# A change to a kernel

A Trainium2 kernel in Tile. Each change is traced through the code before it is run; then its result is given, and at the end why.

## The inputs

From the reference program:

~~~python
D_MODEL = 1024
BATCH = 1
SEQ = 512
DEPTH = 1
GRID_W = 64
CTX_LEN = 256
H_RET = 4
RET_DK = 128
RET_DV = 128
RET_W = H_RET * RET_DV
H_GDN = 4
GDN_DK = 128
GDN_DV = 128
GDN_W = H_GDN * GDN_DV
SHORT_CONV = 3
CHUNK = 128
ROPE_BASE = 10000.0
N_STATE = 2 * RET_W + 2 * GDN_W + 4 * H_GDN
N_QUERY = 2 * RET_W + 2 * GDN_W + 2 * D_MODEL
N_IN = N_STATE + N_QUERY
N_EXPERTS = 64
TOP_K = 8
N_GROUPS = 8
TOPK_GROUPS = 4
D_EXPERT = 256
D_SHARED = 256
ROUTED_SCALE = 2.5
EXPERT_BLOCK = 128
EPS = 1e-6
D_MIX = D_MODEL
CONV_CH = D_MIX // 2
CONV_WIDTH = 31
N_HEADS = 8
HEAD_DIM = (D_MIX - CONV_CH) // N_HEADS
ATTN_W = N_HEADS * HEAD_DIM
NA_ROWS = 8
NA_COLS = 16
QB_W = 16
KB_W = 32
N_EXPERTS_2 = 16
D_EXPERT_2 = 2048
EC_FACTOR = 2
N_MOD = 6
NEG_INF = -1e30
W_IN_COLS = 2 * CONV_CH + 3 * ATTN_W
_drawn_inputs = setup_inputs
def setup_inputs(seed=0):
    out = dict(first_inputs(seed))
    for name, value in second_inputs(seed + 1).items():
        if name != "x":
            out[name + "_2"] = value
    return out
def setup_inputs(seed=0):
    import zlib
    import numpy as np
    out = dict(_drawn_inputs(seed))
    spreads = {}
    factors = {'norm_mix_post': 3.65,
     'norm_ffn_post': 5.486,
     'ret_gn_w': 4.362,
     'gdn_norm_w': 4.1,
     'ctx_2': 3.268,
     'b_mod_2': 4.5,
     'norm_mix_g_2': 8.0,
     'conv_b_2': 8.0,
     'conv_ln_g_2': 8.0,
     'conv_ln_b_2': 8.0,
     'rpb_2': 8.0,
     'norm_ffn_g_2': 8.0}
    for name, (base, spread) in spreads.items():
        noise = np.random.default_rng([zlib.crc32(name.encode()), seed]).standard_normal(out[name].shape)
        drawn = base * np.exp(spread * noise) if base else spread * noise
        out[name] = jnp.asarray(drawn.astype(out[name].dtype))
    for name, factor in factors.items():
        out[name] = (out[name] * factor).astype(out[name].dtype)
    return out
~~~

## The kernel

This version passes the check below. Parts that the changes do not touch are left out, as marked.

~~~python
import itertools
from contextlib import ExitStack
from types import SimpleNamespace
import numpy as np
import concourse.bass as bass
import concourse.tile as tile
from concourse import mybir
from concourse._compat import with_exitstack
F32 = mybir.dt.float32
F32R = mybir.dt.float32r
BF = mybir.dt.bfloat16
I32 = mybir.dt.int32
U32 = mybir.dt.uint32
AF = mybir.ActivationFunctionType
OP = mybir.AluOpType
AX = mybir.AxisListType
PSUM = bass.MemoryType.PSUM
DRAM = bass.MemoryType.DRAM
P = 128
D = 1024
ND = 8
NX = 512
NC_ = 256
NT = 768
EPS = 1e-6
DK = 128
RSQ_DK = DK ** -0.5
NE, FE, CAP, XB = 64, 256, 128, 96
FIRST = 4
# ... lines 30 to 35 stand in the diff
O_NM = O_POS + 8
O_LS8 = O_NM + 4 * 32
O_TOK = O_LS8 + 64
O_ROOM = O_TOK + 4
O_END = O_ROOM + 64
O_COS, O_SIN, O_DF, O_DB = 0, 4 * 64, 4 * 64 + 4 * 128, 4 * 64 + 5 * 128
def make_consts():
    p = np.arange(128)[:, None]
    f = np.arange(128)[None, :]
    sq = np.zeros((N_SQ, 128, 128), np.float32)
    sq[C_ID] = p == f
    sq[C_UI] = p <= f
    sq[C_LI] = p >= f
    sq[C_US] = p < f
    sq[C_LS] = p > f
    sq[C_ONE] = 1.0
    sq[C_IOTA] = f + 0 * p
    tok = np.arange(NX)
    inv = (10000.0 ** (-np.arange(32, dtype=np.float32) / np.float32(32))).astype(np.float32)
    ang = np.concatenate([(tok // 64).astype(np.float32)[:, None] * inv,
                          (tok % 64).astype(np.float32)[:, None] * inv], axis=-1)
    cos = np.cos(ang).astype(np.float32).reshape(4, 128, 64).transpose(1, 0, 2).reshape(128, 256)
    sin = np.sin(ang).astype(np.float32)
    sin = np.concatenate([-sin, sin], axis=-1).reshape(4, 128, 128).transpose(1, 0, 2).reshape(128, 512)
# ... lines 60 to 67 left out
    pos[:, 6] = [NE - e + (FIRST - e) * 2 ** 17 if e < FIRST else NE - e for e in range(128)]
    room = np.broadcast_to(np.array(ROOM, np.float32), (128, NE))
    nm = np.zeros((128, 4, 32), np.float32)
    for n in range(4):
        b0 = min(max(16 * n - 8, 0), 32)
        for q in range(128):
# ... lines 74 to 76 left out
            for w in range(32):
                kc = b0 + w
                nm[q, n, w] = 0.0 if c0 <= kc < c0 + 16 else -1e30
    ls8 = np.broadcast_to(np.tril(np.ones((8, 8), np.float32), -1).reshape(1, 64), (128, 64))
    tok = i[:, None] + 128.0 * np.arange(4, dtype=np.float32)[None]
    kept = np.concatenate([sq.transpose(1, 0, 2).reshape(128, N_SQ * 128), pos, nm.reshape(128, 128), ls8, tok, room], axis=1)
    first = np.concatenate([cos, sin, np.maximum(f - p, 0), np.maximum(p - f, 0)], axis=1)
    return kept.astype(np.float32), first.astype(np.float32)
R_C, R_CC, R_GMIX, R_GFFN, R_CONV, R_RGN, R_GGN = 0, 8, 16, 24, 32, 68, 72
R_C2, R_CC2, R_GMIX2, R_GFFN2, R_CB2, R_LNG, R_LNB = 76, 84, 92, 100, 108, 112, 116
NE2, FE2, CAP2 = 16, 2048, 64
# ... lines 88 to 95 stand in the diff
    for _ in steps:
        for _ in range(n):
            yield
class K:
    def __init__(self, ctx, tc, a, out, dbg, stop):
        self.ctx, self.tc, self.a, self.out, self.dbg, self.stop = ctx, tc, a, out, dbg or {}, stop
        self.nc = tc.nc
        self.cp = ctx.enter_context(tc.tile_pool(name="cp", bufs=1))
        self.wp = ctx.enter_context(tc.tile_pool(name="wp", bufs=NW))
        self.up = ctx.enter_context(tc.tile_pool(name="up", bufs=1))
        self.pp = ctx.enter_context(tc.tile_pool(name="pp", bufs=8, space=PSUM))
        self.dp = ctx.enter_context(tc.tile_pool(name="dp", bufs=1, space=DRAM))
# ... lines 108 to 121 left out
    def ps(self, *shape):
        t = self.pp.tile([P, 512], F32, tag="b", name=self.nm("ps"))
        if not shape:
            return t
        return self.shaped(t[:, :int(np.prod(shape))], shape)
    def u(self, *shape, dt=F32, parts=P, name="u"):
        n = int(np.prod(shape))
        words = (n + 1) // 2 if dt == BF else n
        for tag, size, bufs in CLASSES:
            if words <= size:
                break
        else:
            raise ValueError(shape)
        t = self.up.tile([P, size * (2 if dt == BF else 1)], dt, tag=tag, bufs=bufs, name=self.nm(name))
        return self.shaped(t[:parts, :n], shape)
# ... lines 137 to 144 left out
    def wcols(self, name, c0, n):
        return self.wload(self.a[name][:, c0:c0 + n].rearrange("(k p) f -> p k f", p=P))
    def dump(self, name, ap, *idx):
        if name in self.dbg:
            d = self.dbg[name]
            self.nc.sync.dma_start(d[idx] if idx else d, ap)
    def rsqrt(self, x, n, name="rs"):
        nc = self.nc
        y, si, t = self.u(n, name=name), self.u(n, dt=I32, name="rqi"), self.u(n, name="rqu")
        nc.vector.tensor_scalar(si, x.bitcast(I32), 1, None, op0=OP.logical_shift_right)
        nc.vector.tensor_scalar(y.bitcast(I32), si, -1.0, float(0x5F3759DF), op0=OP.mult, op1=OP.add)
        nc.vector.tensor_mul(t, y, y)
        nc.vector.scalar_tensor_tensor(t, t, -0.5, x, op0=OP.mult, op1=OP.mult)
        nc.vector.scalar_tensor_tensor(y, t, 1.5, y, op0=OP.add, op1=OP.mult)
        nc.vector.tensor_mul(t, y, y)
        nc.vector.tensor_mul(t, t, x)
        c = self.u(n, name="rqc")
        nc.vector.tensor_scalar(c, t, 0.375, -1.25, op0=OP.mult, op1=OP.add)
        nc.vector.tensor_mul(c, c, t)
        nc.vector.scalar_tensor_tensor(y, c, 1.875, y, op0=OP.add, op1=OP.mult)
        return y
# ... lines 166 to 171 left out
    def three(l, r):
        n = range(len(l))
        return [(l[k][i], r[k][j]) for i, j in ((0, 0), (1, 0), (0, 1)) for k in n]
    def acc_mm(self, ps, pairs):
        n = len(pairs)
        for i, (l, r) in enumerate(pairs):
            self.nc.tensor.matmul(ps, l, r, start=(i == 0), stop=(i == n - 1))
    def transposes(self, ps, srcs, parts=P):
        for i, s in enumerate(srcs):
            self.nc.tensor.transpose(ps[:, i], s, self.ident[:parts, :parts])
    def start(self, *gens):
        self.chains += gens
    def wait(self, us):
        end = self.clock + us
        while self.clock < end:
            yield
    def tick(self):
        self.clock += 0.2
        for g in list(self.chains):
            if next(g, self) is self:
                self.chains.remove(g)
    def drain(self):
        while self.chains:
            self.tick()
    def dense(self, ps, pairs, every=2):
        n = len(pairs)
        for i, (l, r) in enumerate(pairs):
            self.nc.tensor.matmul(ps, l, r, start=(i == 0), stop=(i == n - 1))
            cols = max(int(np.prod(r.shape[1:])), 128) / 2400
            self.clock += cols if r.dtype == F32R else 4 * cols
            if i % every == every - 1:
                self.tick()
# ... lines 204 to 210 left out
    def setup(self):
# ... lines 212 to 215 left out
        self.cst = cp.tile([P, O_ROOM], F32, name="cst")
        nc.scalar.dma_start(self.cst, a["consts"][:, :O_ROOM])
        self.sq = lambda i: self.cst[:, i * 128:(i + 1) * 128]
        self.ident, self.ones = self.sq(C_ID), self.sq(C_ONE)
        self.pos = self.cst[:, O_POS:O_NM]
        pt = self.ps(2, P)
# ... lines 222 to 227 left out
        self.lg, self.alog, self.dtb = bc[:, 0:8], bc[:, 8:16], bc[:, 16:24]
# ... lines 229 to 234 left out
        nc.scalar.activation(e, src, AF.Exp, scale=-1.0)
# ... lines 236 to 240 left out
    def mod_part(self, w, b, cm, mcol, bk, pause):
        nc = self.nc
        brow, ps = self.u(512, name="brow"), self.ps()
        load = lambda k: self.wload(self.a[w][k * P:(k + 1) * P, bk * 2048:(bk + 1) * 2048])
        nxt = load(0)
        for k in range(ND):
            wt, nxt = nxt, load(k + 1) if k + 1 < ND else None
# ... lines 248 to 255 left out
        pt = self.ps(4, P)
# ... lines 257 to 274 left out
    def rms_stats(self, tiles):
        nc, n = self.nc, len(tiles)
        ss = self.u(n, name="ss")
        for t, x in enumerate(tiles):
            junk = self.u(D, name="junk")
# ... lines 280 to 282 left out
    def mod_cols(self, gcol, mcol, which_sc, r, tag):
        A = self.cp.tile([P, ND], F32, name="A" + tag)
# ... lines 285 to 287 left out
    def normed_T(self, tiles, A, B, name, perm=False):
        return self.feat_T(self.normed(tiles), A, B, name, perm)
    def normed(self, tiles):
        nc = self.nc
        rs = self.rms_stats(tiles)
# ... lines 293 to 326 left out
    def phase_a(self):
# ... lines 328 to 340 left out
        for i, _ in enumerate(self.mod_part("w_mod", 0, cm, mcol, 0, 3)):
# ... lines 342 to 347 left out
        self.drain()
# ... lines 349 to 360 left out
        gs = [SimpleNamespace(p=p, k=0, v=0, q=0, z=[]) for p in range(2)]
# ... lines 362 to 367 left out
        rs = [SimpleNamespace(p=p, z=[]) for p in range(2)]
# ... lines 369 to 387 left out
        tiles = [(2048, "a")]
# ... lines 389 to 403 left out
    def w_split(self, n, wait):
        for _ in range(wait):
# ... lines 406 to 417 left out
        for _ in self.w_split(n, 0):
# ... lines 419 to 424 left out
        ps = self.ps()[:, :n]
# ... lines 426 to 428 left out
        ps = self.ps()[:, :n]
# ... lines 430 to 442 left out
        pt = self.ps(6, 16)
# ... lines 444 to 447 left out
        be, la, g, gl, eg, egl, et, neg = [new(n) for n in ("be", "la", "g", "gl", "eg", "egl", "et", "neg")]
# ... lines 449 to 451 left out
        nc.vector.tensor_scalar(be, be, 1.0, None, op0=OP.add)
# ... lines 453 to 503 left out
        for ps, n in parts:
# ... lines 505 to 511 left out
        for t, (_, n) in zip(ts, parts):
# ... lines 513 to 521 left out
    def to_rows(self, ts, dsts, scale=1.0):
# ... lines 523 to 529 left out
        for pt, d in zip(pts, dsts):
            self.nc.scalar.activation(d, pt, AF.Copy, scale=scale)
    def unit_rows(self, dsts, scale):
        nc = self.nc
        ss = self.u(8, name="l2ss")
# ... lines 535 to 541 left out
        ss = ss[:, :c]
        nc.vector.tensor_scalar(ss, ss, 4.0 * EPS, None, op0=OP.add)
        rs = self.rsqrt(ss, c)
# ... lines 545 to 559 left out
        for pt, d in zip(pts, dsts):
# ... lines 561 to 651 left out
    def gdn_chain(self, g):
# ... lines 653 to 662 left out
        ss = self.u(8, name="oss")
# ... lines 664 to 667 left out
        rs = self.rsqrt(ss, 8)
# ... lines 669 to 671 left out
    def gdn_scan(self, g):
# ... lines 673 to 684 left out
        for step in range(6):
# ... lines 686 to 701 left out
            for i, (d, h) in enumerate(ch):
                n = n_(d)
                R = g.Rx[d][:, 4 * h + n] if n < 4 else g.Rc[d][:, 2 * h + n - 4]
# ... lines 705 to 769 left out
        ps = self.feat3(self.w_next()[0], self.hx, NX)
        t = self.u(NX, name="gsp")
        nc.scalar.activation(t, ps, AF.Tanh, scale=0.5)
        nc.gpsimd.dma_start(self.gsp[2 * dt_ + br], t)
    def gdn_inverse(self, g):
# ... lines 775 to 786 left out
        for _ in range(3):
# ... lines 788 to 803 left out
        def part(Ls, nI, d, b0, out):
            L = Ls[d]
            bs = slice(b0, b0 + nI)
            R, X = self.u(nI, P, name="R"), self.u(nI, 64, name="X")
# ... lines 808 to 876 left out
        live = []
# ... lines 878 to 915 left out
    def ret_feats(self, r):
# ... lines 917 to 922 left out
        for what, ts in (("k", 6), ("v", 6), ("q", 4)):
            w = self.w_next()
            for t in range(ts):
# ... lines 926 to 930 left out
                if what == "v" or t >= 4:
                    X, C = (r.Vx, r.Vc) if what == "v" else (r.Kx, r.Kc)
# ... lines 933 to 935 left out
    def ret_chain(self, r):
# ... lines 937 to 942 left out
        for h in range(2):
# ... lines 944 to 948 left out
            cur = [None, None]
# ... lines 950 to 997 left out
        st, mv, ve = self.u(8, 6, name="bst"), self.u(8, 2, name="bmv"), self.u(8, name="bve")
# ... lines 999 to 1004 left out
        rs = self.rsqrt(ve, 8)
# ... lines 1006 to 1010 left out
    def mix_out(self):
        nc = self.nc
        mT, parts = [self.u(2, NX, name="mT") for _ in range(4)], []
        raw = [[self.wrows(n, 256 * i, 2) for i in range(2)] for n in ("w_gdn_out", "w_ret_out")]
        for br in (1, 0):
# ... lines 1016 to 1019 left out
            ws, ys = [], []
# ... lines 1021 to 1041 left out
    def mix_rows(self):
# ... lines 1043 to 1048 left out
        A = self.mod_cols(self.col[:, R_GFFN:R_GFFN + 8], mcol, 4, 0, "f1")
        rows, self.Af = [G], A
        for cols, n in ((A, "Ar"), (mcol[:, 24:32, 0], "Br")):
            rows.append(self.bcast_row(cols, n))
            self.tick()
        return rows
    def square_split(self, raw, hf, wait):
        if hf == 0:
            self.wsq = [[], []]
        for w in raw:
            for _ in range(wait):
                yield
            hi, lo = self.split(w[:, :, hf * 512:hf * 512 + 512], (2, 512), self.nc.gpsimd, "wq")
            self.wsq[hf] += [(hi[:, j], lo[:, j]) for j in range(2)]
    def square_mm(self, x, raw, step):
        for hf in range(2):
            while len(self.wsq[hf]) < ND:
                self.tick()
            if hf == 0:
                self.start(self.square_split(raw, 1, 2))
            for t in range(4):
                ps = self.ps()
                self.dense(ps, self.three([[v[:, t * P:(t + 1) * P] for v in x[k]] for k in range(ND)], self.wsq[hf]), 6)
                step(t, hf, ps)
    def phase_b(self):
        nc, a, cp, mcol, mT = self.nc, self.a, self.cp, self.mcol, self.mT
        self.h2d = self.dp.tile([NX, D], F32, name="h2d")
        self.acc = self.dp.tile([NX, D], F32, name="acc")
        self.x1 = [self.u(D, name="xr") for _ in range(4)]
        for t in range(4):
# ... lines 1079 to 1148 stand in the diff
        wkv = [self.wcols("w_in_2", 1536 + 256 * i, 256) for i in range(2)]
        self.overflow()
        wkv += [self.wcols("w_in_2", 1536 + 256 * i, 256) for i in (2, 3)]
        ys = [self.u(D, name="moe") for _ in range(4)]
        for t in range(4):
            nc.sync.dma_start(ys[t], self.acc[t * P:(t + 1) * P])
            self.dump("moe1", ys[t], slice(t * P, t * P + P))
        self.x2 = self.x1
# ... lines 1157 to 1168 left out
        self.drain()
    def to_mixer(self, ys, G):
        nc, mcol = self.nc, self.mcol2
        st = []
        for p in range(2):
            ss = self.u(2, name="ss")
# ... lines 1175 to 1177 left out
        for p in range(2):
            nc.vector.tensor_scalar(st[p], st[p], 1.0 / D, EPS, op0=OP.mult, op1=OP.add)
            rs, ss = self.rsqrt(st[p], 2), self.u(2, name="ss")
            for i in range(2):
                y, x = ys[2 * p + i], self.x2[2 * p + i]
                nc.vector.scalar_tensor_tensor(y, y, rs[:, i:i + 1], G, op0=OP.mult, op1=OP.mult)
                (nc.vector if i else nc.gpsimd).tensor_add(x, x, y)
                self.dump("x2", x, slice((2 * p + i) * P, (2 * p + i) * P + P))
                nc.scalar.activation(self.u(D, name="junk"), x, AF.Square, accum_out=ss[:, i:i + 1])
            st[p] = ss
            yield
        for p in range(2):
            nc.vector.tensor_scalar(st[p], st[p], 1.0 / D, EPS, op0=OP.mult, op1=OP.add)
            rs = self.rsqrt(st[p], 2)
            for i in range(2):
                t = 2 * p + i
                if i:
                    nc.scalar.activation(ys[t], self.x2[t], AF.Copy, scale=rs[:, i:i + 1])
                else:
                    nc.vector.tensor_scalar(ys[t], self.x2[t], rs[:, i:i + 1], None, op0=OP.mult)
            yield
        while not self.kv_done:
            yield
        B, self.hp = mcol[:, 0:8, 0], []
        for k in range(ND):
            if k % 2 == 0:
                hi, lo = [self.u(2, NX, dt=F32R, name="hp" + c) for c in "hl"]
            pt, raw = self.ps(4, P), self.u(NX, name="hpr")
            self.transposes(pt, [x[:, k * P:(k + 1) * P] for x in ys])
            turned = lambda v: v.rearrange("p (m r c) -> p r m c", m=8, c=8)
            src = pt.rearrange("p t f -> p (t f)").rearrange("p (r m c) -> p r m c", m=8, c=8)
            nc.scalar.activation(turned(hi[:, k % 2]), src, AF.Identity, scale=self.A2x[:, k:k + 1], bias=B[:, k:k + 1])
# ... lines 1210 to 1216 stand in the diff
        v = self.u(1, name="fv")
        nc.vector.tensor_add(v, ss[:, 0:1], ss[:, 1:2])
        nc.vector.tensor_scalar(v, v, 1.0 / D, EPS, op0=OP.mult, op1=OP.add)
        rs = self.rsqrt(v, 1)
        for hf in range(2):
            h = slice(hf * 512, hf * 512 + 512)
# ... lines 1223 to 1230 stand in the diff
            if i == 0:
# ... lines 1232 to 1263 stand in the diff
        ss = self.u(n, name="ss")
        for t, x in enumerate(tiles):
            nc.scalar.activation(self.u(D, name="junk"), x, AF.Square, accum_out=ss[:, t:t + 1])
            yield
        nc.vector.tensor_scalar(ss, ss, 1.0 / D, EPS, op0=OP.mult, op1=OP.add)
        rs = self.rsqrt(ss, n)
        for t, x in enumerate(tiles):
            nc.vector.tensor_scalar(x, x, rs[:, t:t + 1], None, op0=OP.mult)
        for _ in range(wait):
            yield
        for k in range(ND):
# ... lines 1275 to 1278 left out
            nc.scalar.copy(bigs[-1][:, k % per], pt.rearrange("p t f -> p (t f)"))
            yield
    def route_setup(self):
        nc, cp, a = self.nc, self.cp, self.a
        self.wr = self.u(ND, NE, name="wr")
        nc.scalar.dma_start(self.wr, a["w_router"].rearrange("(k p) e -> p k e", p=P))
        shift = self.ps()[:, :NE]
        self.acc_mm(shift, [(self.mcol[:, 24 + k:25 + k, 0].to_broadcast([P, P]), self.wr[:, k]) for k in range(ND)])
        self.lsh = self.u(NE, name="lsh1")
        nc.scalar.copy(self.lsh, shift)
        nc.vector.tensor_mul(self.wr, self.wr, self.Af[:, :, None].to_broadcast([P, ND, NE]))
        self.rbias = self.u(NE, name="rbias")
        nc.scalar.dma_start(self.rbias, a["router_bias"].to_broadcast([P, NE]))
        mk = self.mk = self.u(2, P, dt=BF, name="mk")
        nc.vector.tensor_copy(mk[:, 0], self.sq(C_US))
        nc.vector.memset(mk[:, 1], 1.0)
        self.selb = self.u(4, NE, dt=BF, name="selb")
        self.pm, self.wts = self.u(4, NE, name="pm"), self.u(4, NE, name="wtsk")
        self.sconst = self.u(4, 3, dt=BF, name="sconst")
        nc.vector.tensor_copy(self.sconst[:, :, 0], self.pos[:, 5:6].to_broadcast([P, 4]))
        for t in range(4):
            nc.vector.memset(self.sconst[:, t, 1:2], float(P * t))
        nc.vector.memset(self.sconst[:, :, 2], 1.0)
        self.aux = self.u(4, NE, 3, dt=BF, name="aux")
        self.iota4 = self.sq(C_IOTA)[:, None, :].to_broadcast([P, 4, P])
# ... lines 1304 to 1356 stand in the diff
        nc.vector.tensor_sub(r, w, aux[:, :, :, 0])
        nc.vector.tensor_copy(aux[:, :, :, 1], r)
        nc.vector.tensor_sub(r, r, aux[:, :, :, 1])
        nc.vector.tensor_copy(aux[:, :, :, 2], r)
    def slot_mm(self, ps, G, aux):
        self.acc_mm(ps[:, 0:3], [(G[:, t], self.sconst[:, t]) for t in range(4)])
        self.acc_mm(ps[:, 3:6], [(G[:, t], aux[:, t]) for t in range(4)])
    def slot_cols(self, ps, n):
        nc = self.nc
        idx, f, w = self.u(n, dt=I32, name="sidx"), self.u(n, name="sf"), self.u(n, name="sw")
        c = self.u(n, 6, name="sc")
# ... lines 1368 to 1375 left out
        for _ in self.slots_steps(b0):
            self.clock += 1.0
    def slots_steps(self, b0):
        nc = self.nc
        pm, aux, c0 = (self.pm, self.aux, b0) if b0 < FIRST else (self.pms, self.auxs, b0 - FIRST)
        n = min(4, len(BLOCKS) - b0)
        bank, G = self.ps(), []
        ps = self.shaped(bank[:, :6 * n], (n, 6))
        for i in range(n):
            G.append(self.u(4, P, dt=BF, name="G"))
            nc.vector.tensor_tensor(G[i], self.iota4, pm[:, :, c0 + i:c0 + i + 1].to_broadcast([P, 4, P]), op=OP.is_equal)
        yield from self.wait(W5)
        for i in range(n):
            self.slot_mm(ps[:, i], G[i], aux[:, :, c0 + i])
        idx, sw = self.slot_cols(ps, n)
        for i in range(n):
            self.table[b0 + i] = idx[:, i:i + 1], sw[:, i:i + 1]
# ... lines 1393 to 1395 left out
            self.four = self.nc.sync.value_load(self.order[:, i // 4:i // 4 + 1], min_val=0, max_val=NE ** 4 - 1)
        return self.nc.s_assert_within((self.four >> (6 * (i % 4))) & (NE - 1), 0, NE - 1,
                                       skip_runtime_bounds_check_because="six bits of the number")
    def first(self, st):
        while self.routed < 4:
# ... lines 1401 to 1407 stand in the diff
            w = self.wload(src)
            return [w[:, 0:4], w[:, 4:8]]
        ts = [self.u(4, FE, name="wu") for _ in range(2)]
        for j in range(2):
            self.nc.sync.dma_start(ts[j], src[:, 4 * j:4 * j + 4])
        return ts
    def load_down(self, src):
        ts = [self.u(D, name="wd") for _ in range(2)]
# ... lines 1416 to 1425 stand in the diff
    def ex_gather(self, b, table=None):
        c = CAP if table else BLOCKS[b][2]
        xg = self.xg[b % 4][:c]
        idx, sw = [v[:c] for v in table or self.table[b]]
        self.nc.gpsimd.indirect_dma_start(out=xg, out_offset=None, in_=self.h2d,
                                          in_offset=bass.IndirectOffsetOnAxis(ap=idx, axis=0),
                                          bounds_check=NX - 1, oob_is_err=False)
        return {"xg": xg, "idx": idx, "sw": sw, "c": c}
    def ex_split(self, w, lo):
        out = []
        for raw, eng in zip(w, lo):
            hi, low = self.split(raw, (4, FE), eng, name="we")
            out += [(hi[:, k], low[:, k]) for k in range(4)]
# ... lines 1439 to 1444 stand in the diff
            self.transposes(pt, [s["xg"][:, (4 * h + k) * P:(4 * h + k + 1) * P] for k in range(4)], c)
            hi, lo = self.split(pt, (4, c), name="xT")
            s["xT"] += [(hi[:, k], lo[:, k]) for k in range(4)]
    def ex_gu(self, s, w, i):
# ... lines 1449 to 1455 stand in the diff
            nc.vector.tensor_mul(h, h, s["ps"][:, 1])
    def ex_hT(self, s):
        nc, c = self.nc, s["c"]
        pt = self.ps(2, c)
        self.transposes(pt, [s["h"][:, k * P:(k + 1) * P] for k in range(2)], c)
        s["hT"] = self.u(2, c, name="ehT")
        nc.vector.tensor_copy(s["hT"], pt)
    def ex_down(self, s):
        nc, c = self.nc, s["c"]
        y = self.u(D, name="ey")[:c]
        for hf in range(2):
            ps = self.ps()[:c]
            self.acc_mm(ps, [(s["hT"][:, k], s["wd"][k][:, hf * 512:(hf + 1) * 512]) for k in range(2)])
            if hf == 0:
# ... lines 1470 to 1509 stand in the diff
        self.acc_mm(pc[:NE, 0:1], [(self.selb[:, t], self.mk[:, 1, 0:1]) for t in range(4)])
        self.acc_mm(pc[:NE, NE:2 * NE], [(self.mk[:, 1, :NE], self.selb[:, t]) for t in range(4)])
        key, place = self.u(1, parts=NE, name="okey"), self.u(1, parts=NE, name="oplace")
        keys, R = self.u(NE, parts=NE, name="okeys"), self.u(FIRST + NE, parts=NE, name="orank")
        nc.gpsimd.memset(R, 0.0)
        nc.scalar.copy(self.cnt, pc[:NE, 0:1])
        nc.vector.scalar_tensor_tensor(key, pc[:NE, 0:1], float(2 * NE), self.pos[:NE, 6:7], op0=OP.mult, op1=OP.add)
# ... lines 1517 to 1520 left out
        nc.tensor.transpose(kr[:NE, 0:NE], self.pos[:NE, 6:7].to_broadcast([NE, NE]), self.ident[:NE, :NE])
        nc.vector.scalar_tensor_tensor(keys, keys, float(2 * NE), kr[:NE, 0:NE], op0=OP.mult, op1=OP.add)
        nc.vector.tensor_scalar(keys, keys, key, None, op0=OP.is_gt)
        nc.vector.tensor_reduce(place, keys, axis=AX.X, op=OP.add)
        nc.vector.tensor_scalar(R[:, 1:NE + 1], self.sq(C_IOTA)[:NE, 0:NE], place, None, op0=OP.is_equal)
        room = self.u(1, parts=NE, name="oroom")
        nc.vector.tensor_mul(keys, R[:, 1:NE + 1], self.room)
        nc.vector.tensor_reduce(room, keys, axis=AX.X, op=OP.add)
        nc.vector.tensor_copy(R[:, FIRST:FIRST + 1], R[:, FIRST + 1:FIRST + 2])
        for src, dst in ((self.pm, pT), (self.wts, wT)):
# ... lines 1531 to 1533 left out
            nc.scalar.copy(dst, pt[:NE])
# ... lines 1535 to 1545 left out
        ps = self.ps(2, 4, nb)
# ... lines 1547 to 1555 left out
        self.w_parts(self.auxs, w, self.u(4, nb, name="wres"))
        self.sorted, self.own = True, (room, pT, wT)
    def over_plan(self):
# ... lines 1559 to 1565 left out
        nc.vector.tensor_reduce(ex, ge, axis=AX.X, op=OP.add)
# ... lines 1567 to 1582 left out
        for t in range(4):
            px = self.ps(2, XB)
            tok, vs = slice(t * P, (t + 1) * P), []
# ... lines 1586 to 1609 left out
    def over_slots(self, k8):
        nc = self.nc
        aux, r = self.u(4, 1, 3, dt=BF, name="oaux"), self.u(4, 1, name="ores")
# ... lines 1613 to 1615 left out
        ps = self.ps(1, 6)
        self.slot_mm(ps[:, 0], G, aux[:, :, 0])
        return self.slot_cols(ps, 1)
    def overflow(self):
        nc, tc = self.nc, self.tc
        n = nc.values_load(self.nX, min_val=0, max_val=XB)
        with tc.For_i(0, n, 1) as x:
# ... lines 1623 to 1626 left out
            wg, wu, wd = self.expert_split(self.expert_loads(nc.sync.value_load(cell, min_val=0, max_val=NE - 1), 0))
            idx, sw = self.over_slots(k8)
# ... lines 1629 to 1651 left out
        pt = self.ps(1, P)
# ... lines 1653 to 1704 left out
    def conv_tail(self, ys):
# ... lines 1706 to 1717 left out
        st, mv, ve = self.u(4, 6, name="cst"), self.u(4, 2, name="cmv"), self.u(4, name="cve")
# ... lines 1719 to 1724 left out
        rs = self.rsqrt(ve, 4)
# ... lines 1726 to 1773 left out
        for _ in half(0):
            next(taps, None)
        for _ in taps:
            pass
        return (qT, kT, ((Vt[0], Vt[1]), (Vb[0], Vb[1]), (Vb[1], Vb[2]), (Vt[2], Vt[3]))), half(1)
    def attention(self, qkv, dense, fill):
# ... lines 1780 to 1784 left out
        st, bts, pos, sums = {}, {}, {}, {}
# ... lines 1786 to 1871 left out
        for _ in fill:
            pass
    def phase_d(self):
        nc, cp, mcol = self.nc, self.cp, self.mcol2
        wo = self.wo2
        wr = self.u(ND, NE2, name="wr2")
# ... lines 1878 to 1882 left out
        A = self.mod_cols(self.col[:, R_GFFN2:R_GFFN2 + 8], mcol, 4, 0, "f2")
        G = self.bcast_row(mcol[:, 16:24, 0], "G21")
        Ar, Br = self.bcast_row(A, "Ar2"), self.bcast_row(mcol[:, 24:32, 0], "Br2")
# ... lines 1886 to 1888 left out
        mk = self.mk2 = self.u(2, P, dt=BF, name="mk2")
# ... lines 1890 to 1893 left out
        lsh = self.u(NE2, name="lsh")
        nc.scalar.copy(lsh, shift)
        nc.vector.tensor_mul(wr, wr, A[:, :, None].to_broadcast([P, ND, NE2]))
        hs, sums = [None] * 4, [self.u(2, name="ss") for _ in range(4)]
        xT = [None] * 4
# ... lines 1899 to 1908 left out
        self.drain()
# ... lines 1910 to 1912 left out
        xT = self.expert2_in(0, hs)
        for e in range(NE2):
            nxt = (lambda: self.expert2_in(e + 1, hs)) if e + 1 < NE2 else (lambda: None)
            xT = self.expert2(e, xT, gh, nxt)
    def split_row(self, cols, name):
        nc = self.nc
        dst, ps = self.u(512, name=name), self.ps(4, P)
# ... lines 1920 to 1927 left out
    def afford(self, t, hf, ss, Ar, Br, hs, w, lsh, xT, aff):
        nc, x = self.nc, self.x2[t]
        yield
        pt = self.ps(4, P)
# ... lines 1932 to 1939 left out
        rs = self.rsqrt(v, 1)
        yield
        ps = self.ps()
        self.acc_mm(ps[:, :NE2], [(xT[:, k], w[:, k]) for k in range(ND)])
        yield
        lg, mx, sm, af = self.u(NE2, name="lg2"), self.u(1, name="mx2"), self.u(1, name="sm2"), self.wt2[:, t]
        nc.vector.scalar_tensor_tensor(lg, ps[:, :NE2], rs, lsh, op0=OP.mult, op1=OP.add)
        nc.vector.tensor_reduce(mx, lg, axis=AX.X, op=OP.max, negate=True)
        nc.scalar.activation(af, lg, AF.Exp, bias=mx, accum_out=sm)
# ... lines 1949 to 1954 left out
        nc.scalar.activation(h, x, AF.Copy, scale=rs)
# ... lines 1956 to 1967 left out
        pt = self.ps(4, NE2)
        self.transposes(pt, [cur[:, t * P:(t + 1) * P] for t in range(4)], NE2)
        sel, selb = self.u(4, NE2, name="sel2"), self.u(4, NE2, dt=BF, name="selb2")
        nc.vector.tensor_scalar(selb, pt, -1e29, None, op0=OP.is_lt)
        nc.vector.tensor_scalar(sel, pt, -1e29, None, op0=OP.is_lt)
        pp = self.ps(4, NE2)
# ... lines 1974 to 1976 left out
        nc.vector.scalar_tensor_tensor(self.sl2, pp, 1.0, sel, op0=OP.add, op1=OP.mult)
# ... lines 1978 to 1989 left out
        xg, xT = self.u(4, P, name="xg2"), self.u(2, 4, CAP2, name="xT2")
        nc.vector.tensor_copy(xg.rearrange("p a b -> p (a b)"), px)
        pt = self.ps(4, P)
        self.transposes(pt, [xg[:, c] for c in range(4)])
        nc.scalar.copy(xT, pt.rearrange("p c (j s) -> p j c s", j=2))
        xT = xT.rearrange("p j c s -> p (j c) s")
# ... lines 1996 to 2004 left out
        pt = self.ps(4, P)
# ... lines 2006 to 2030 left out
        hT = [self.u(4, P, name="hT2") for _ in range(2)]
# ... lines 2032 to 2039 left out
        py = self.ps()
# ... lines 2041 to 2052 left out
        ss = self.u(8, name="ss")
# ... lines 2054 to 2122 left out
~~~

## The check

Each version is built for the chip and then run in the instruction-level simulator with its race detector on. The run must end, and the outputs must be finite and agree with the reference within bounds. A version can fail by a data race, a semaphore race, a deadlock, NaN or inf, wrong values, a read of memory that it has not written, or a refusal by the build. The simulator fills memory that was never written with NaN and refuses most reads of bytes that still belong to an earlier tile. Tile gives a tile its slot at its first write; tiles of one tag take their slots in the order in which the code first writes them, while other ready work may be reordered; a deadlock over slots is found when the kernel is built.

## Change 1, to the kernel above

~~~diff
--- before.py
+++ after.py
@@ -30,6 +30,7 @@
 FALLING = ((1, 192), (3, 128), (4, 104), (4, 96), (4, 88), (4, 80), (4, 76), (8, 72), (8, 64), (8, 56), (8, 48), (4, 40))
 ROOM = [CAP] * FIRST + [c for n, c in FALLING for _ in range(n)]
 BLOCKS = [(r, lo, min(c - lo, CAP)) for r, c in enumerate(ROOM) for lo in range(0, c, CAP)]
+NB, NS = len(BLOCKS), NX // CAP
 C_ID, C_UI, C_LI, C_US, C_LS, C_ONE, C_IOTA = range(7)
 N_SQ = 7
 O_POS = N_SQ * 128
@@ -88,8 +89,8 @@
 BIG = float(1 << 20)
 NW = 4
 AHEAD, EARLY = 1, 3
-EVERY = 4
-W1, W2, W3, W4, W5 = 5.5, 1.8, 5.0, 6.0, 3.0
+OFTEN = 3
+W1, W2, W4, W5 = 5.5, 1.8, 6.0, 3.0
 TAPS = 16
 CLASSES = (("z", 64, 12), ("s", 128, 24), ("u1", 256, 8), ("u2", 512, 12), ("u4", 1024, 30))
 def slowly(steps, n):
@@ -1079,70 +1080,70 @@
             nc.scalar.dma_start(self.x1[t], a["x"][t * P:(t + 1) * P])
         G, Ar, Br = self.rows1
         self.route_setup()
-        hT, mixed = [None] * 4, [[self.u(2, name="ss")] for _ in range(4)]
+        mixed = [[self.u(2, name="ss")] for _ in range(4)]
+        self.xT1, self.mixes, self.sq1 = {}, {}, [self.u(2, name="ss") for _ in range(2)]
         def step(t, hf, ps):
             m = self.u(512, name="mx")
             nc.scalar.activation(self.u(512, name="junk2"), ps, AF.Square, scale=0.5, accum_out=mixed[t][0][:, hf:hf + 1])
             nc.vector.tensor_mul(m, ps, G[:, hf * 512:hf * 512 + 512])
             mixed[t].append(m)
             if hf:
-                hT[t] = self.u(ND, P, name="h2T")
-                self.start(self.to_experts(t, mixed[t], Ar, Br, hT[t]))
+                self.start(self.to_experts(t, mixed[t]))
+            if hf and t % 2:
+                self.start(self.route(t - 1, Ar, Br))
         self.square_mm(mT, self.wo, step)
         self.xg = [self.u(D, name="xg") for _ in range(4)]
         for t in range(4):
             nc.gpsimd.memset(self.xg[t], 0.0)
-            nc.scalar.dma_start(self.acc[t * P:(t + 1) * P], self.xg[t])
-        self.tok = self.u(4, dt=I32, name="tok")
-        nc.vector.tensor_copy(self.tok, self.cst[:, O_TOK:O_TOK + 4])
-        wsh = self.wcols("w_sh_gate", 0, 256), self.wcols("w_sh_up", 0, 256)
-        raw = {e: self.expert_loads(e, e) for e in range(EARLY)}
+        raw = {NE: self.weights_loads(a["w_sh_gate"], a["w_sh_up"], a["w_sh_down"], 0)}
+        raw.update((e, self.expert_loads(e, e)) for e in range(EARLY))
         st = {}
         self.start(self.first(st))
-        self.shared(hT, *wsh)
-        self.drain()
-        n, nxt, nl, ws = len(BLOCKS), 2, EARLY, {}
-        for b in range(n + 1):
+        n, nxt, nl, ws = NS + NB, NS + 2, EARLY, {NE: self.expert_split(raw.pop(NE))}
+        key = lambda p: (NE, P * p) if p < NS else BLOCKS[p - NS][:2]
+        for t in range(NS):
+            st[t] = {"c": CAP, "sw": 1.0, "row": t}
+        for p in range(n + 1):
+            b = p - NS
+            if p == 0:
+                self.ex_T(st[0])
             if b == 0:
-                self.ex_T(st[0])
                 self.start(self.sort_plan())
             while b + 2 == FIRST and not self.sorted:
                 self.tick()
-            if b + 2 == FIRST or b >= FIRST and b % 4 == 0 and b + 4 < n:
+            if b + 2 == FIRST or b >= FIRST and b % 4 == 0 and b + 4 < NB:
                 self.slots(FIRST if b < FIRST else b + 4)
-            while nxt < min(n, b + 4) and nxt in self.table:
-                st[nxt] = self.ex_gather(nxt)
+            while b >= 0 and nxt < min(n, p + 4) and nxt - NS in self.table:
+                st[nxt] = self.ex_gather(nxt - NS)
                 nxt += 1
-            while nl < min(n, b + 1 + AHEAD):
+            while nl < min(NB, b + 1 + AHEAD):
                 r, lo, _ = BLOCKS[nl]
                 if lo == 0:
                     raw[r] = self.expert_loads(r if r < FIRST else self.expert_at(nl - FIRST), r)
                 nl += 1
-            if b == 0:
-                ws[0] = self.expert_split(raw.pop(0))
-            if b < n:
-                cur = ws[BLOCKS[b][0]]
-                st[b]["wd"] = cur[2]
-                if b + 1 < n and BLOCKS[b + 1][1] == 0:
-                    r = BLOCKS[b + 1][0]
+            if p < n:
+                cur = ws[key(p)[0]]
+                st[p]["wd"] = cur[2]
+                if p + 1 < n and key(p + 1)[1] == 0:
+                    r = key(p + 1)[0]
                     ws[r] = self.expert_split(raw.pop(r))
-                self.ex_gu(st[b], cur[0], 0)
-            if b > 0:
-                self.ex_hT(st[b - 1])
-            if b < n:
-                self.ex_gu(st[b], cur[1], 1)
-            if b + 1 < n:
-                self.ex_T(st[b + 1])
-            if b > 0:
-                self.ex_down(st.pop(b - 1))
+                self.ex_gu(st[p], cur[0], 0)
+            if p > 0:
+                self.ex_hT(st[p - 1])
+            if p < n:
+                self.ex_gu(st[p], cur[1], 1)
+            if p + 1 < n:
+                while p + 1 not in st:
+                    self.tick()
+                self.ex_T(st[p + 1])
+            if p > 0:
+                self.ex_down(st.pop(p - 1))
             self.tick()
             if b == 8:
                 self.start(slowly(self.over_plan(), 4))
-            if b == n - 9:
-                self.start(self.shared_down())
-            if b == n - 13:
+            if p == n - 13:
                 self.start(slowly(self.ctx2_rows(), 6))
-            if b == n - 5:
+            if p == n - 5:
                 gb = self.load_bcast("norm_ffn_post")
                 G = self.bcast_row(mcol[:, 40:48, 0], "G2")
                 nc.gpsimd.tensor_mul(G, G, gb)
@@ -1210,7 +1211,7 @@
             nc.vector.tensor_scalar(turned(raw), src, self.A2x[:, k:k + 1], B[:, k:k + 1], op0=OP.mult, op1=OP.add)
             nc.gpsimd.tensor_sub(lo[:, k % 2], raw, hi[:, k % 2].bitcast(F32))
             self.hp.append((hi[:, k % 2], lo[:, k % 2]))
-    def to_experts(self, t, mixed, Ar, Br, hT):
+    def to_experts(self, t, mixed):
         nc, x = self.nc, self.x1[t]
         ss = mixed[0]
         yield
@@ -1223,8 +1224,7 @@
             nc.vector.scalar_tensor_tensor(x[:, h], mixed[1 + hf], rs, x[:, h], op0=OP.mult, op1=OP.add)
         xT = self.u(ND, P, name="x1T")
         yield from self.wait(W1)
-        sq = self.u(1, name="ss")
-        nc.scalar.activation(self.u(D, name="junk"), x, AF.Square, accum_out=sq)
+        nc.scalar.activation(self.u(D, name="junk"), x, AF.Square, accum_out=self.sq1[t // 2][:, t % 2:t % 2 + 1])
         for i in range(2):
             pt = self.ps(4, P)
             self.transposes(pt, [x[:, k * P:(k + 1) * P] for k in range(4 * i, 4 * i + 4)])
@@ -1232,32 +1232,7 @@
                 nc.scalar.copy(xT[:, 0:4], pt)
             else:
                 nc.vector.tensor_copy(xT[:, 4:8], pt)
-        nc.vector.tensor_scalar(sq, sq, 1.0 / D, EPS, op0=OP.mult, op1=OP.add)
-        rs = self.rsqrt(sq, 1)
-        yield from self.wait(W2)
-        ps = self.ps()
-        lg = ps[:, :NE]
-        self.acc_mm(lg, [(xT[:, k], self.wr[:, k]) for k in range(ND)])
-        yield
-        lgs = self.u(NE, name="lgs")
-        nc.vector.scalar_tensor_tensor(lgs, lg, rs, self.lsh, op0=OP.mult, op1=OP.add)
-        self.start(self.moved(t, rs, Ar, Br, hT))
-        yield from self.route(t, lgs)
-    def moved(self, t, rs, Ar, Br, hT):
-        nc, mix = self.nc, self.u(D, name="mix")
-        nc.vector.scalar_tensor_tensor(mix, self.x1[t], rs, Ar, op0=OP.mult, op1=OP.mult)
-        nc.gpsimd.tensor_add(mix, mix, Br)
-        nc.scalar.dma_start(self.h2d[t * P:(t + 1) * P], mix)
-        self.dump("h2", mix, slice(t * P, t * P + P))
-        yield from self.wait(W3)
-        for i in range(2):
-            pt = self.ps(4, P)
-            self.transposes(pt, [mix[:, k * P:(k + 1) * P] for k in range(4 * i, 4 * i + 4)])
-            if i == 0:
-                nc.scalar.copy(hT[:, 0:4], pt)
-            else:
-                nc.vector.tensor_copy(hT[:, 4:8], pt)
-        self.ready += 1
+        self.xT1[t] = xT
     def rows_T(self, tiles, bigs, name, wait):
         nc, n = self.nc, len(tiles)
         per = 1024 // (n * P)
@@ -1304,53 +1279,77 @@
         self.cnt = cp.tile([NE, 1], F32, name="cnt")
         self.room = self.u(NE, parts=NE, name="room")
         nc.scalar.dma_start(self.room, a["consts"][:NE, O_ROOM:])
-        self.ready = self.routed = 0
+        self.routed = 0
         self.sorted, self.table = False, {}
-    def route(self, t, lg):
-        nc = self.nc
-        sc, bi, sel = [self.u(NE, name=n) for n in ("rsc", "rbi", "rsel")]
+    def route(self, t, Ar, Br):
+        nc = self.nc
+        while t + 1 not in self.xT1:
+            yield
+        sq = self.sq1[t // 2]
+        nc.vector.tensor_scalar(sq, sq, 1.0 / D, EPS, op0=OP.mult, op1=OP.add)
+        rs = self.rsqrt(sq, 2)
+        yield from self.wait(W2)
+        ps = self.ps(2, NE)
+        for i in range(2):
+            self.acc_mm(ps[:, i], [(self.xT1[t + i][:, k], self.wr[:, k]) for k in range(ND)])
+        yield
+        lg = self.u(2, NE, name="lgs")
+        for i in range(2):
+            nc.vector.scalar_tensor_tensor(lg[:, i], ps[:, i], rs[:, i:i + 1], self.lsh, op0=OP.mult, op1=OP.add)
+        sc, bi, sel = [self.u(2, NE, name=n) for n in ("rsc", "rbi", "rsel")]
         nc.scalar.activation(sc, lg, AF.Exp, scale=-1.0)
+        for i in range(2):
+            mix = self.u(D, name="mix")
+            nc.scalar.activation(mix, self.x1[t + i], AF.Copy, scale=rs[:, i:i + 1])
+            nc.gpsimd.tensor_mul(mix, mix, Ar)
+            nc.gpsimd.tensor_add(mix, mix, Br)
+            nc.scalar.dma_start(self.h2d[(t + i) * P:(t + i + 1) * P], mix)
+            self.dump("h2", mix, slice((t + i) * P, (t + i + 1) * P))
+            self.mixes[t + i] = mix
         nc.vector.tensor_scalar(sc, sc, 1.0, None, op0=OP.add)
         nc.vector.reciprocal(sc, sc)
-        nc.vector.tensor_add(bi, sc, self.rbias)
-        m8 = self.u(8, 8, name="m8")
-        b3 = bi.rearrange("p (g j) -> p g j", j=8)
-        for i in range(8):
+        nc.vector.tensor_add(bi, sc, self.rbias[:, None, :].to_broadcast([P, 2, NE]))
+        m8 = self.u(16, 8, name="m8")
+        b3 = bi.rearrange("p t (g j) -> p (t g) j", j=8)
+        for i in range(16):
             nc.vector.max(m8[:, i], b3[:, i])
-        gs = self.u(8, name="gs")
-        nc.vector.tensor_add(gs, m8[:, :, 0], m8[:, :, 1])
-        gt, eq = self.u(8, 8, name="ggt"), self.u(8, 8, name="geq")
-        s3 = [P, 8, 8]
-        g_o, g_i = gs[:, None, :].to_broadcast(s3), gs[:, :, None].to_broadcast(s3)
-        ls8 = self.cst[:, O_LS8:O_LS8 + 64].rearrange("p (g j) -> p g j", g=8)
+        gs = self.u(2, 8, name="gs")
+        nc.vector.tensor_add(gs.rearrange("p t g -> p (t g)"), m8[:, :, 0], m8[:, :, 1])
+        gt, eq = self.u(2, 8, 8, name="ggt"), self.u(2, 8, 8, name="geq")
+        s4 = [P, 2, 8, 8]
+        g_o, g_i = gs[:, :, None, :].to_broadcast(s4), gs[:, :, :, None].to_broadcast(s4)
+        ls8 = self.cst[:, O_LS8:O_LS8 + 64].rearrange("p (o g j) -> p o g j", o=1, g=8).to_broadcast(s4)
         nc.vector.tensor_tensor(gt, g_o, g_i, op=OP.is_gt)
         nc.vector.tensor_tensor(eq, g_o, g_i, op=OP.is_equal)
         nc.vector.tensor_mul(eq, eq, ls8)
         nc.vector.tensor_add(gt, gt, eq)
-        keep, km = self.u(8, name="keep"), self.u(8, name="km")
-        nc.vector.tensor_reduce(keep, gt, axis=AX.X, op=OP.add)
+        keep, km = self.u(16, name="keep"), self.u(16, name="km")
+        nc.vector.tensor_reduce(keep, gt.rearrange("p t g j -> p (t g) j"), axis=AX.X, op=OP.add)
         nc.vector.tensor_scalar(keep, keep, 4.0, None, op0=OP.is_lt)
         nc.vector.tensor_scalar(km, keep, 1e30, -1e30, op0=OP.mult, op1=OP.add)
+        s3 = [P, 16, 8]
         nc.vector.tensor_mul(b3, b3, keep[:, :, None].to_broadcast(s3))
         nc.vector.tensor_add(b3, b3, km[:, :, None].to_broadcast(s3))
-        v8 = self.u(8, name="v8")
-        nc.vector.max(v8, bi)
-        nc.vector.match_replace(sel, v8, bi, -3e30)
-        nc.vector.tensor_scalar(self.selb[:, t], sel, -2e30, None, op0=OP.is_lt)
+        v8 = self.u(2, 8, name="v8")
+        for i in range(2):
+            nc.vector.max(v8[:, i], bi[:, i])
+            nc.vector.match_replace(sel[:, i], v8[:, i], bi[:, i], -3e30)
+        nc.vector.tensor_scalar(self.selb[:, t:t + 2], sel, -2e30, None, op0=OP.is_lt)
         nc.vector.tensor_scalar(sel, sel, -2e30, None, op0=OP.is_lt)
         yield from self.wait(W4)
-        pp = self.ps()
-        self.acc_mm(pp[:, :NE], [(self.mk[:, 1], self.selb[:, i]) for i in range(t)] + [(self.mk[:, 0], self.selb[:, t])])
-        wts, ws = self.wts[:, t], self.u(1, name="ws")
+        pp = self.ps(2, NE)
+        for j in range(2):
+            self.acc_mm(pp[:, j], [(self.mk[:, 1], self.selb[:, i]) for i in range(t + j)] + [(self.mk[:, 0], self.selb[:, t + j])])
+        wts, ws = self.wts[:, t:t + 2], self.u(2, name="ws")
         nc.vector.tensor_mul(wts, sc, sel)
         nc.vector.tensor_reduce(ws, wts, axis=AX.X, op=OP.add)
         nc.vector.reciprocal(ws, ws)
-        nc.vector.tensor_scalar(wts, wts, ws, 2.5, op0=OP.mult, op1=OP.mult)
-        pm = self.pm[:, t]
-        nc.vector.scalar_tensor_tensor(pm, pp[:, :NE], 1.0, sel, op0=OP.add, op1=OP.mult)
+        nc.vector.scalar_tensor_tensor(wts, wts, 2.5, ws[:, :, None].to_broadcast([P, 2, NE]), op0=OP.mult, op1=OP.mult)
+        pm = self.pm[:, t:t + 2]
+        nc.vector.scalar_tensor_tensor(pm, pp, 1.0, sel, op0=OP.add, op1=OP.mult)
         nc.vector.tensor_scalar(pm, pm, -1.0, None, op0=OP.add)
-        self.w_parts(self.aux[:, t:t + 1], wts.rearrange("p (o e) -> p o e", o=1), self.u(1, NE, name="wres"))
-        self.routed += 1
+        self.w_parts(self.aux[:, t:t + 2], wts, self.u(2, NE, name="wres"))
+        self.routed += 2
     def w_parts(self, aux, w, r):
         nc = self.nc
         nc.vector.tensor_copy(aux[:, :, :, 0], w)
@@ -1401,7 +1400,7 @@
             yield
         yield from self.slots_steps(0)
         for i in range(2):
-            st[i] = self.ex_gather(i)
+            st[NS + i] = self.ex_gather(i)
     def load_up(self, src, i):
         src = src.rearrange("(k p) f -> p k f", p=P)
         if not i:
@@ -1416,10 +1415,12 @@
         for k in range(2):
             self.nc.sync.dma_start(ts[k], src[k * P:(k + 1) * P])
         return ts
+    def weights_loads(self, gate, up, down, r):
+        g, u = [self.load_up(w, 0 < r < EARLY or i) for i, w in enumerate((gate, up))]
+        return g, u, self.load_down(down)
     def expert_loads(self, e, r):
-        a, e = self.a, slice(e, e + 1) if isinstance(e, int) else bass.ds(e, 1)
-        g, u = [self.load_up(a[n][e].rearrange("o d f -> (o d) f"), 0 < r < EARLY or i) for i, n in enumerate(("w_gate", "w_up"))]
-        return g, u, self.load_down(a["w_down"][e].rearrange("o f d -> (o f) d"))
+        e = slice(e, e + 1) if isinstance(e, int) else bass.ds(e, 1)
+        return self.weights_loads(*[self.a[n][e].rearrange("o a b -> (o a) b") for n in ("w_gate", "w_up", "w_down")], r)
     def expert_split(self, raw):
         v, g = self.nc.vector, self.nc.gpsimd
         return self.ex_split(raw[0], (v, v)), self.ex_split(raw[1], (v, g)), raw[2]
@@ -1439,6 +1440,10 @@
         return out
     def ex_T(self, s):
         nc, c = self.nc, s["c"]
+        if "row" in s:
+            while s["row"] not in self.mixes:
+                self.tick()
+            s["xg"] = self.mixes.pop(s["row"])
         s["xT"] = []
         for h in range(2):
             pt = self.ps(4, c)
@@ -1449,7 +1454,7 @@
         nc, c = self.nc, s["c"]
         if i == 0:
             s["ps"] = self.ps(2, FE)[:c]
-        self.dense(s["ps"][:, i], self.three(s["xT"], w), ND)
+        self.dense(s["ps"][:, i], self.three(s["xT"], w), OFTEN if "row" in s else ND)
         if i == 1:
             h = s["h"] = self.u(FE, name="eh")[:c]
             nc.scalar.activation(h, s["ps"][:, 0], AF.Silu)
@@ -1470,40 +1475,11 @@
                 nc.scalar.activation(y[:, 0:512], ps, AF.Copy, scale=s["sw"])
             else:
                 nc.vector.tensor_scalar(y[:, 512:], ps, s["sw"], None, op0=OP.mult)
+        if "row" in s:
+            nc.scalar.dma_start(self.acc[s["row"] * P:(s["row"] + 1) * P], y)
+            return
         nc.gpsimd.indirect_dma_start(out=self.acc, out_offset=bass.IndirectOffsetOnAxis(ap=s["idx"], axis=0),
                                      in_=y, in_offset=None, bounds_check=NX - 1, oob_is_err=False, compute_op=OP.add)
-    def shared(self, hT, wg, wu):
-        nc = self.nc
-        gu = [self.u(2, NX, name="gush") for _ in range(2)]
-        for t in range(4):
-            for _ in range(16):
-                if self.ready <= t:
-                    self.tick()
-            for j in range(2):
-                ps = self.ps(2, P)
-                for i, w in enumerate((wg, wu)):
-                    self.dense(ps[:, i], [(w[:, k, j * P:(j + 1) * P], hT[t][:, k]) for k in range(ND)], EVERY)
-                nc.scalar.copy(gu[j][:, :, t * P:(t + 1) * P], ps)
-        self.drain()
-        self.hsh = [self.u(NX, name="hsh") for _ in range(2)]
-        for h, g in zip(self.hsh, gu):
-            nc.scalar.activation(h, g[:, 0], AF.Silu)
-            nc.gpsimd.tensor_mul(h, h, g[:, 1])
-    def shared_down(self):
-        nc, hs = self.nc, self.hsh
-        wd = self.load_down(self.a["w_sh_down"])
-        for _ in range(18):
-            yield
-        for t in range(4):
-            y = self.u(D, name="ysh")
-            for hf in range(2):
-                ps = self.ps()
-                self.acc_mm(ps, [(hs[k][:, t * P:(t + 1) * P], wd[k][:, hf * 512:(hf + 1) * 512]) for k in range(2)])
-                nc.scalar.copy(y[:, hf * 512:(hf + 1) * 512], ps)
-                yield
-                yield
-            nc.gpsimd.indirect_dma_start(out=self.acc, out_offset=bass.IndirectOffsetOnAxis(ap=self.tok[:, t:t + 1], axis=0),
-                                         in_=y, in_offset=None, bounds_check=NX - 1, oob_is_err=False, compute_op=OP.add)
     def sort_plan(self):
         nc = self.nc
         pc = self.ps()
~~~

### Trace

1. The diff, hunk by hunk.
   - Constants: `NB, NS = len(BLOCKS), NX // CAP`, so NS = 4; `EVERY` and `W3` go, `OFTEN = 3` comes.
   - `phase_b`: `hT`, the zeroing DMA into `acc`, `tok`, `shared` and the `drain()` before the loop go. The shared expert becomes `raw[NE]` and positions p = 0..3. Tag u4 and pool wp are touched.
   - `to_experts`: the square sum goes into `self.sq1[t // 2][:, t % 2:t % 2 + 1]`, and `self.xT1[t] = xT` is set.
   - `moved` goes; `route` takes two tiles and writes `mix`, `h2d`, `selb`, `wts`, `pm`, `aux`.
   - `first` stores gathers at `st[NS + i]`.
   - `weights_loads` is factored out of `expert_loads`.
   - `ex_T`, `ex_gu` and `ex_down` get a `"row"` case; `shared` and `shared_down` go.

2. Names. NX and CAP are set above line 33. `key(p)` gives (64, 0), (64, 128), (64, 256), (64, 384), then `BLOCKS[p - 4][:2]`. At p = 0..2, `key(p + 1)[1]` is nonzero, so no split. At p = 3 it is `BLOCKS[0]`, lo = 0, and `raw.pop(0)` is split. `ws[NE]` exists before the loop. `st[p]` for p = 4, 5 comes from `first`, and `while p + 1 not in st: self.tick()` covers p = 4 and p = 5. The indices close.

3. Is `acc` written before the scatter-adds? `ex_down` at p = 1..4 writes rows 0..3 by `nc.scalar.dma_start(self.acc[...], y)` with c = 128, four times 128 = 512 rows. The first adding DMA comes at p = 5. All go through the one DRAM tile `acc`, whose accesses Tile orders. The Trainium skill's DMA page demands a completion wait for an accumulate beside another write, and Tile generates it. No uninitialised row remains.

4. The paired route. `ps(2, NE)` is 128 fp32 columns of one bank, with two groups one after the other: group i = 0 finishes its eight matmuls before i = 1 starts. The PSUM page of the Trainium skill warns about groups open at the same time; a later `first_mm` clears bits, not the finished data. `pp` is the same. `scalar_tensor_tensor(pm, pp, 1.0, sel, ...)` has one PSUM input. `b3` is [128, 16, 8], and the 16 `max` calls each take 8 values. `self.mixes` is filled after its DMA is issued, and `ex_T` ticks until it is there. Nothing fails here.

5. Slots of tag u4 (30). Which tiles are u4? Everything of 513 to 1024 fp32 words, among them `xr` (D), `xg` (D), `wu` (4 × 256), `wd` (D), `we` (4 × 256), `x1T`, `mix`, `junk`. Loads by `load_up` with `i` false go to wp instead.

   Loads before the loop, by `0 < r < EARLY or i`:
   - NE with r = 0: gate in wp, up 2 `wu`, down 2 `wd`: 4 u4.
   - e = 0, r = 0: likewise 4.
   - e = 1: gate 2, up 2, down 2: 6.
   - e = 2: 6.
   Sum 20. The old kernel had 4 + 6 + 6 = 16, with the two shared weights in wp.

   Tiles already written and kept: `x1` 4 (it becomes `x2` later) and `xg` 4 (memset before the loads, gathered into later). So 28 are held once the loads are issued, before `Ar` and `Br`, whose allocation in `bcast_row` is left out, are counted.

6. The next u4 writes in code order. Between `raw.update(...)` and the line `ws = n, ..., {NE: self.expert_split(raw.pop(NE))}` there is no tick; `self.start` only appends to the list. `ex_split(raw[0], (v, v))` runs two halves, and `hi, low = self.split(raw, (4, FE), eng, name="we")` returns two pieces per half. The body of `split` is left out; its PSUM-source use in `ex_T` and its `hi`/`lo` operands of `dense` indicate two fresh tiles. So the gate alone takes 4 u4: first half, slots 29 and 30; second half, 31 and 32.

7. Can any of the 30 be released first?
   - `wu` and `wd` of e = 0, 1, 2 are released by splits at p = 3 and later, which write later `we` tiles, or by `ex_down` after those.
   - `wu` of NE is released by the up split, which writes `we` tiles after the gate's four.
   - `wd` of NE is released after `ex_down` at p = 1..4, which needs `h` from both gate and up.
   - `xg` is released after its last use, deep in the loop or later; `x1` stays in use as `x2` past `to_mixer`.
   - The two gate `we` tiles already placed: `ex_gu(st[0], cur[0], 0)` uses `three(s["xT"], w)`, whose first pass runs hi over all eight k. Pass (1, 0) uses the hi weights again and pass (0, 1) the lo weights, both after k = 4..7 of pass (0, 0), which read the second half's hi. The matmuls accumulate in one PSUM group, and TensorE keeps matmul order by the Trainium skill's TensorE page. So neither first-half tile is released without the second half's.
   - Earlier transients (`junk`, an `x1T` of a completed chain, `mT`, `wsq`) are released by earlier work, but they are outside the 28 and give no room beyond 30.
   Every holder waits on a tile that comes later in the tag's order: the third gate tile never gets a slot.

8. Does the same count condemn the passing version? There `raw` held 16, with `x1` 4 and `xg` 4: 24. `self.drain()` stood before the loop, so `mix`, `x1T` and the old `hT` were finished, and `gush` had passed into `hsh` of tag u2. The four gate tiles made 28, the first up half 30. `ex_gu(st[0], cur[0], 0)` needs only the gate tiles, so it released four before the second up half. It fits, so the count agrees with the constant 30. The old `hT` was first written in `moved`, so it held no slot earlier.

9. Correction for uncertainty in `split`: if it made the lo piece in place, the gate would take 2 and reach 30. The up halves then ask for slots 31 and 32, before the `x1T`, `junk` and `mix` of the later tiles. Any `Ar` and `Br` in u4 add two more, and `mixes` 2 and 3 still need slots. The removed `drain()` leaves those chains pending, so this reading overruns too unless the left-out lines put much elsewhere.

10. Remaining places. `st[t]["sw"] = 1.0` is a legal immediate for both engines. wp holds two gate loads, under NW = 4. `mix` is multiplied on GpSimd from SBUF only. None competes with step 7.

11. Forecast: the data ordering and the routing arithmetic close. The certain fault is in slots of u4: 28 tiles held with their releases all later in the order, and 4 needed at once for the shared gate, against 30. This is met when the kernel is built, on every schedule, as a slot deadlock.

Verdict before the run: it deadlocks (chance of passing: 9 in 100).

### Result

The version deadlocked.

~~~text
DeadlockException: Deadlock detected!
Tile weh_1439_6926 (needed by I-6928, InstTensorCopy from kernel.py::169) is waiting for a slot of tag 'u4' of pool 'up' (bufs=30); all of that tag's slots are held by Ar_1264_6156, Br_1269_6178, wd_1420_6888, wd_1421_6889, wd_1425_6898, wd_1426_6899, wd_1431_6910, wd_1432_6911, wd_1437_6922, wd_1438_6923, wu_1418_6884, wu_1419_6885, wu_1423_6894, wu_1424_6895, wu_1427_6902, wu_1428_6903, wu_1429_6906, wu_1430_6907, wu_1433_6914, wu_1434_6915, wu_1435_6918, wu_1436_6919, xg_1413_6874, xg_1414_6875, xg_1415_6876, xg_1416_6877, xr_1331_6459, xr_1332_6460, xr_1333_6461, xr_1334_6462.
If the tiles on a line above must be live at the same time, raise bufs= for their tag or give some of them another tag.
  line 2095, in kernel: with tile.TileContext(nc, schedule_with_timeline_sim=True) as tc:
~~~

## Trying a fix

Steps 5 to 7 found this fault. `Ar_1264_6156` and `Br_1269_6178` are the two tiles that step 5 left uncounted: with four `xr`, four `xg`, twelve `wu` and eight `wd` they fill all 30 slots, so even the first gate tile, `weh_1439_6926`, gets none.

~~~diff
--- before.py
+++ after.py
@@ -89,5 +89,5 @@
 BIG = float(1 << 20)
 NW = 4
-AHEAD, EARLY = 1, 3
+AHEAD, EARLY = 1, 1
 OFTEN = 3
 W1, W2, W4, W5 = 5.5, 1.8, 6.0, 3.0
~~~

Twelve u4 loads move behind the shared expert. Before its split 18 tiles stand, and its eight pieces make at most 26. With its two `wu` gone 24 remain; likely two `mix` and two `x1T` make 28, `junk` 29. Routed expert 1 then loads at b = 0 through `nl`, gate in wp, as later experts do. The new interleaving may hide a second shortage in z, u1 or u2, whose users are partly left out; that is the main risk. Chance of passing: 70 in 100.

The patched version passed the check.

The pass confirms that the preload's count was the fault and that no shortage in z, u1 or u2 lay behind it; it was not run on a chip. The patch cures the deadlock and gives up the preloads of experts 1 and 2 ahead of the shared expert. Of the twelve u4 tiles that leave the preload, eight are loaded later in u4; the other four held the two gates, which `0 < r < EARLY` now sends to wp. The eight pieces are a guess at `split`.

## Why change 1 failed

The rule is the one stated under the check: a tile gets its slot at its first write, in code order within a tag, so a first write fails for good when each holder's release depends on that tile or on later tiles of that tag. Before the change two things kept the first split safe: only 16 `u4` weight tiles were loaded there, and `self.drain()` had finished the chains that read `Ar` and `Br`, so 24 slots were held.

On a chip. The build stops while the instructions are being ordered, so no program exists and nothing reaches a chip.

The trace in hindsight. Steps 5 to 7 decided it: 20 loaded tiles plus 8 kept, with every release later in the tag's order. Three statements are false. Step 6, "slots 29 and 30", and step 7, "The two gate `we` tiles already placed": `Ar` and `Br` hold those two slots, so the first gate tile already waits, not only the third, which step 7 names. Step 11, "28 tiles held": 30 are held. Step 5 set `Ar` and `Br` aside because `bcast_row` is left out; the message settles that both are in `u4`. Steps 6 and 9 guessed at `split`, whose body is left out; the result does not need its second piece. The patched version holds 18 at that point.

To carry over. When a change adds preloads ahead of a split or removes a drain, list every tile of that tag still held there, including broadcast rows that pending chains have yet to read. If they fill all slots, at least one of them must have a release that depends neither on the new tile nor on a later tile of the tag.
